# A change to a kernel

A Trainium2 kernel in raw Bass. Each change is traced through the code before it is run; then its result is given, and at the end why.

## The inputs

From the reference program:

~~~python
D_MODEL = 1024
BATCH = 1
SEQ = 128
DEPTH = 2
DEC_BATCH = 1
DEC_SEQ = 256
PAST_LEN = 128
GRID_W = 64
BRANCH_W = 512
N_BRANCH = 4
H_M = 4
DK_M = 128
DV_M = 128
H_D = 4
DQK_D = 64
DV_D = 128
H_G = 4
DK_G = 64
DV_G = 128
GATE_RANK = 16
GLA_TAU = 16.0
CONV_W = 31
N_GROUPS = 4
EXPERTS_PER_GROUP = 4
TOP_K = 2
D_EXPERT = 512
CHUNK = 64
QBLOCK = 128
ROPE_BASE = 10000.0
EPS = 1e-6
N_MOD = 6
IN_SIZES = (H_M * DK_M, H_M * DK_M, H_M * DV_M, H_M * DV_M, 2 * H_M, 2 * H_M,
            H_D * 2 * DQK_D, H_D * 2 * DQK_D, H_D * DV_D,
            H_G * DK_G, H_G * DK_G, H_G * DV_G, 2 * GATE_RANK, H_G * DV_G,
            BRANCH_W, BRANCH_W,
            N_BRANCH * D_MODEL)
N_IN = sum(IN_SIZES)
kernel_name = 'hybrid_mlstm_diffattn_gla_conv_hmoe_dit_step'
~~~

The reference program's inputs, by name, type and shape:

~~~text
x_prompt: float32 [1, 128, 1024]
x_sample: float32 [1, 256, 1024]
c: float32 [1, 1024]
cache_diff_k: float32 [1, 2, 128, 4, 128]
cache_diff_v: float32 [1, 2, 128, 4, 128]
state_mlstm_C: float32 [1, 2, 2, 4, 128, 128]
state_mlstm_n: float32 [1, 2, 2, 4, 128]
state_mlstm_m: float32 [1, 2, 2, 4]
state_gla_S: float32 [1, 2, 2, 4, 64, 128]
c_ctx: float32 [1024]
w_mod: float32 [2, 1024, 6144]
b_mod: float32 [2, 6144]
norm1: float32 [2, 1024]
w_in: float32 [2, 1024, 10288]
b_m_i: float32 [2, 8]
b_m_f: float32 [2, 8]
lam_q1: float32 [2, 64]
lam_k1: float32 [2, 64]
lam_q2: float32 [2, 64]
lam_k2: float32 [2, 64]
w_gla_up: float32 [2, 2, 16, 256]
b_gla_gate: float32 [2, 2, 256]
w_dw: float32 [2, 31, 512]
conv_ln_g: float32 [2, 512]
conv_ln_b: float32 [2, 512]
hnorm_m: float32 [2, 512]
hnorm_d: float32 [2, 512]
hnorm_g: float32 [2, 512]
w_branch: float32 [2, 4, 512, 1024]
w_out: float32 [2, 1024, 1024]
norm2: float32 [2, 1024]
w_group_router: float32 [2, 1024, 4]
w_expert_router: float32 [2, 1024, 16]
w_e1: float32 [2, 4, 4, 1024, 512]
w_e3: float32 [2, 4, 4, 1024, 512]
w_e2: float32 [2, 4, 4, 512, 1024]
final_norm: float32 [1024]
~~~

## The kernel

This version passes the check below. Parts that the changes do not touch are left out, as marked.

~~~python
import math
from contextlib import ExitStack
import concourse.bass as bass
from concourse import mybir
F32 = mybir.dt.float32
ACT = mybir.ActivationFunctionType
ALU = mybir.AluOpType
AX = mybir.AxisListType
P = 128
D = 1024
DEPTH = 2
SEQ = 128
DEC = 256
T = SEQ + DEC
NT = T // P
KD = D // P
W = 512
H = 4
DK_M, DQK, DK_G, DV = 128, 64, 64, 128
CW = 31
PAD = CW // 2
UPAD = PAD + SEQ + PAD + DEC + PAD
NG, EPG, DE = 4, 4, 512
# ... lines 24 to 29 stand in the diff
MASKED = -1e30
GR, CA, CB, GQK, DQ, DKK, MO, MQ, MK = range(9)
NCH = 9
NTOK = 3
NMOD = 12
# ... lines 35 to 37 left out
for _n, _w in (("norm1", KD), ("norm2", KD), ("bmod", 6 * KD), ("taps", 4 * CW), ("ln_g", 4), ("ln_b", 4),
               ("hn_m", 4), ("hn_d", 4), ("hn_g", 4), ("lam", 4), ("b_i", 1), ("b_f", 1), ("m0", 1),
               ("router", KD * 20), ("w_up", 512),
               ("S0", 2 * 2 * P), ("C0", 2 * H * (DV + 1)), ("k_cache", H * P), ("v_cache", H * P)):
    PAR[_n] = (_c, _c + _w)
    _c += _w
NPAR = _c
NEARLY = KD * (P + 32)
# ... lines 46 to 52 stand in the diff
NCST = _c
def tok(t):
    return slice(t * P, (t + 1) * P)
CTX, LAT = slice(0, SEQ), slice(SEQ, T)
class Signal:
    def __init__(self, sem, per_layer, credit=0):
        self.sem, self.per_layer, self.credit = sem, per_layer, credit
    def at(self, layer, k):
        return layer * self.per_layer + (k + self.credit)
class Chain:
    def __init__(self, engine, sem, per_layer):
        self.engine, self.sem, self.per_layer, self.n = engine, sem, per_layer, 0
        self.layer = 0
    def step(self, instruction):
        instruction.then_inc(self.sem, 1)
# ... lines 68 to 74 stand in the diff
    with ExitStack() as ctx:
        def sb(name, shape):
            return ctx.enter_context(nc.sbuf_tensor(name, shape, F32))
        def sig(name, per_layer, credit=0):
            return Signal(ctx.enter_context(nc.semaphore(name)), per_layer, credit)
        psum = [ctx.enter_context(nc.psum_tensor(f"psum{i}", [P, 1024], F32)) for i in range(4)]
        def bank(b):
            return psum[b // 2][:, (b % 2) * 512:(b % 2) * 512 + 512]
# ... lines 83 to 85 left out
        pc_flat = sb("pc", [P, NCH * 4 * T])
        pc = pc_flat[:, :].rearrange("p (s c t) -> p s c t", s=NCH, c=4)
        ring = [r[:, :] for r in ring]
        ring += [pc_flat[:, i * 4096:(i + 1) * 4096] for i in range(3)]
        merged = pc_flat[:, MQ * 4 * T:(MQ + 2) * 4 * T].rearrange("p (k t) -> p k t", k=KD)
        mva = sb("mva", [P, NT, H, DV + 1])
        dv = sb("dv", [P, NT, W])
        gv = sb("gv", [P, NT, W])
# ... lines 94 to 96 left out
        scrA, scrB = scr[:, 0:4 * T], scr[:, 4 * T:8 * T]
# ... lines 98 to 120 left out
        ident, ones = cc("ident"), cc("ones")
# ... lines 122 to 126 left out
        S0 = pp("S0").rearrange("p (d a n) -> p d a n", d=2, a=2)
# ... lines 128 to 133 left out
        lev = [cc("lev_f"), cc("lev_b")]
        tri = [cc("tri_f"), cc("tri_b")]
        neg = [cc("neg_f"), cc("neg_b")]
# ... lines 137 to 139 left out
        m_exp = [scrA[:, i * 512:(i + 1) * 512] for i in range(2)]
        m_s = [scrB[:, i * 512:(i + 1) * 512] for i in range(2)]
        free = CB * 4 * T
        m_x = pc_flat[:, free:free + 4 * (DV + 1)].rearrange("p (a n) -> p a n", a=2)
        m_nd = pc_flat[:, free + 516:free + 516 + 3 * (DV + 1)].rearrange("p (a n) -> p a n", a=3)
        kstate = pc_flat[:, free + 904:free + 1032]
        st_out = pc_flat[:, free + 1032:free + 1032 + DV + 1]
        cmean = scrB[:, 0:T]
# ... lines 148 to 164 stand in the diff
        d_wt = scr[:, 1920:2304]
        x_h = scr[:, 0:1024].rearrange("p (k n) -> p k n", k=KD)
        x_y = scr[:, 1024:2048]
        x_s, x_g = scr[:, 2048:2560], scr[:, 2560:3072]
        yflat = ytok[:, :, :].rearrange("p t n -> p (t n)")
        x_gT = yflat[:, 0:512]
        x_p = yflat[:, 512:896].rearrange("p (t n) -> p t n", t=NT)
        x_pw = yflat[:, 896:1280].rearrange("p (t n) -> p t n", t=NT)
        x_pT = [pc_flat[:, 12288 + i * T:12288 + (i + 1) * T] for i in range(2)]
        htok = [dv, gv]
        wb = ytok[:, 0, 0:T]
        e_t = scrA.rearrange("p (a t) -> p a t", a=4)
# ... lines 177 to 235 left out
        lame_ready = sig("lame_ready", 1)
        ga_ready = sig("ga_ready", 1)
        la_done = sig("la_done", 1)
        la_exp = sig("la_exp", 1)
# ... lines 240 to 255 stand in the diff
        gs_done = sig("gla_state_done", 4)
        gs_copied = sig("gla_state_copied", 8)
        go_copied = sig("gla_o_copied", 4)
        conv_acc = sig("conv_acc", 1)
# ... lines 260 to 317 left out
        def _(sp):
            sp.dma_start(cst[:, :], cst_d).then_inc(loaded.sem, 16)
            sp.dma_start(xT[:, :, :], x_d).then_inc(loaded.sem, 16)
            def fill(slot, src, l, k):
                sp.dma_start(ring[slot], src).then_inc(slot_in[slot].sem, 16)
            def rearr(a):
                return a.rearrange("a p n -> (a p) n")
            with sp.Fori(0, DEPTH) as l:
# ... lines 326 to 353 left out
                sp.dma_start(ko_d[bass.ds(l, 1)].rearrange("a p h n -> (a p) h n"), pc[:, DKK, :, CTX]).then_inc(outs.sem, 16)
                sp.wait_ge(tok_copied.sem, tok_copied.at(l, 9))
                sp.dma_start(rearr(vo_d[bass.ds(l, 1)]), dv[:, 0, :]).then_inc(outs.sem, 16)
# ... lines 357 to 363 left out
                for n in range(8):
                    sp.wait_ge(gs_copied.sem, gs_copied.at(l, n + 1))
# ... lines 366 to 376 left out
                def expert_fill(e, par_, j):
                    src = we13_d[bass.ds(l * 32 + e * 2 + j, 1)] if j < 2 else we2_d[bass.ds(l * 16 + e, 1)]
# ... lines 379 to 391 left out
                sp.sem_inc(spill_asked.sem, 1)
                spilled = sp.value_load(spill[0:1, 0:1], min_val=0, max_val=1)
                with sp.If(spilled > 0):
                    def spill_fill(e, p, j):
                        src = we13_d[bass.ds(l * 32 + e * 2 + j, 1)] if j < 2 else we2_d[bass.ds(l * 16 + e, 1)]
                        sp.dma_start(ring[3 * p + j], rearr(src)).then_inc(sp_slot[3 * p + j].sem, 16)
# ... lines 398 to 408 left out
                with sp.Else():
                    for s in sp_slot:
                        sp.sem_inc(s.sem, s.per_layer)
# ... lines 412 to 415 left out
        def _(pe):
# ... lines 417 to 427 left out
            with pe.Fori(0, DEPTH) as l:
# ... lines 429 to 490 left out
                def m_front(i):
# ... lines 492 to 505 left out
                    for n, (s, t) in enumerate(((0, 0), (1, 1), (2, 2), (off_s, off_t))):
                        mm = pe.matmul(Q[:, n * P:(n + 1) * P], k[:, tok(s)], q[:, tok(t)], start=True, stop=True,
                                       skip_group_check=True)
                    mm.then_inc(qk_done.sem, 1)
                def m_back(i):
# ... lines 511 to 518 left out
                    for t in range(NT):
                        two = t == off_t
                        pe.matmul(V[:, t * N:(t + 1) * N], S[:, tok(t)], mva[:, t, h, :], start=True, stop=not two,
                                  skip_group_check=True)
# ... lines 523 to 550 left out
                def d_scores(u):
# ... lines 552 to 554 left out
                    B = bank(u % 2)
                    half = slice(64 * c, 64 * c + 64)
# ... lines 557 to 559 left out
                    else:
                        pe.matmul(B[:, 0:DEC], q, pc[half, DKK, h, LAT], start=True, stop=True)
                        mm = pe.matmul(B[:, DEC:T], q, k_cache[half, h, :], start=True, stop=True,
                                       skip_group_check=True)
# ... lines 564 to 587 left out
                for t in range(NT):
                    mm = pe.matmul(bank(4 + t), gaT[0:33, tok(t)], w_up, start=True, stop=True)
# ... lines 590 to 592 left out
                for u in range(4):
                    pair, d = divmod(u, 2)
                    if u >= 2:
                        pe.wait_ge(g_ready.sem, g_ready.at(l, u - 1))
                    B = bank(u % 2)
                    lc = slice(d * 256 + pair * P, d * 256 + pair * P + P)
                    near, far = (1, 2) if d == 0 else (2, 1)
                    pe.matmul(B[:, CTX], la[:, 0, lc], tri[d], start=True, stop=True)
                    pe.matmul(B[:, tok(near)], la[:, near, lc], tri[d], start=True, stop=True, skip_group_check=True)
# ... lines 602 to 646 stand in the diff
                    mm = pe.matmul(bank(6)[:, 0:T], ones, pc[:, CA, c, :], start=c == 0, stop=c == 3)
                mm.then_inc(conv_sum.sem, 1)
                pe.wait_ge(conv_sq.sem, conv_sq.at(l, 1))
                for c in range(4):
                    mm = pe.matmul(bank(7)[:, 0:T], ones, e_t[:, c, :], start=c == 0, stop=c == 3)
# ... lines 652 to 692 left out
                for n in range(6):
                    half, t = divmod(n, 3)
# ... lines 695 to 703 left out
                for s in range(NT):
                    mm = pe.matmul(bank(7)[:, NT * NE:(NT + 1) * NE], ones, sel[:, s, :], start=s == 0, stop=s == NT - 1,
                                   skip_group_check=True)
# ... lines 707 to 756 left out
                pe.sem_inc(spill_asked.sem, 1)
# ... lines 758 to 795 left out
                with pe.Else():
                    for s in (rtt_done, wb_done, ab_done, y_done):
                        pe.sem_inc(s.sem, s.per_layer)
# ... lines 799 to 801 left out
        def _(ac):
# ... lines 803 to 808 left out
            ac.sem_inc(ch_copied.sem, 2)
            ac.sem_inc(tok_copied.sem, 2)
            ac.sem_inc(gate_sig.sem, 2)
            ac.wait_ge(loaded.sem, 32)
            ac.activation(small[:, 0:16], cc("cond"), ACT.Exp, scale=-1.0).then_inc(setup_s.sem, 1)
# ... lines 814 to 817 left out
            def inverse_rms(l, n):
# ... lines 819 to 821 left out
                ac.activation(rstd[:, :], rstd[:, :], ACT.Exp, scale=-0.5).then_inc(rstd_ready.sem, 1)
            def norm(l, which):
# ... lines 824 to 826 left out
                for k in range(KD):
                    ac.wait_ge(xn_ready.sem, l * 16 + (8 * which + k + 1))
                    for c, cols_ in enumerate((CTX, LAT)):
                        o = ac.activation(hT[:, k, cols_], hT[:, k, cols_], ACT.Identity,
                                          scale=amp[:, which, k, c:c + 1],
                                          bias=mod[:, 24 * which + k, c:c + 1])
                o.then_inc(h_ready.sem, 1)
            def finish(l, b):
# ... lines 835 to 837 left out
                ac.activation(small[:, 12:24], small[:, 12:24], ACT.Exp, scale=-0.5).then_inc(fin_rs.sem, 1)
# ... lines 839 to 844 left out
            with ac.Fori(0, DEPTH) as l:
# ... lines 846 to 860 left out
                ac.activation(pc[:, CB, :, :], pc[:, CB, :, :], ACT.Sigmoid).then_inc(cb_sig.sem, 1)
                with ac.Fori(1, NCH // RING) as i:
                    ch_copy(l, i)
                for j in range(NTOK):
                    for t in range(NT):
                        g = j * 3 + t
                        ac.wait_ge(tok_done.sem, tok_done.at(l, g + 1))
                        B = bank(2 + g % 2)
# ... lines 869 to 874 left out
                ac.activation(small[:, 42:44], bank(7)[:, 256:258], ACT.Exp).then_inc(lame_ready.sem, 1)
# ... lines 876 to 907 left out
                for i in range(8):
                    ac.wait_ge(st_done.sem, st_done.at(l, i + 1))
                    ac.wait_ge(outs.sem, l * outs.per_layer + 16 * (4 + i))
                    ac.activation(st_out, bank(0)[:, 0:DV + 1], ACT.Copy).then_inc(st_copied.sem, 1)
# ... lines 912 to 928 left out
                for t in range(NT):
                    chain.step(ac.activation(scrB[:, t * 512:(t + 1) * 512], bank(4 + t), ACT.Abs))
                chain.settle()
                chain.step(ac.activation(scrB, scrB, ACT.Exp, scale=-1.0))
                chain.settle()
                ac.activation(scrB, scrB, ACT.Ln, bias=ones[:, 0:1]).then_inc(la_exp.sem, 1)
                for u in range(4):
                    ac.wait_ge(g_done.sem, g_done.at(l, u + 1))
# ... lines 937 to 967 stand in the diff
                            ac.activation(ytok[:, :, head * P:(head + 1) * P],
                                          bank(4 + hh)[:, 0:T].rearrange("p (t n) -> p t n", t=NT), ACT.Copy)\
                              .then_inc(go_copied.sem, 1)
                finish(l, 2)
                ac.wait_ge(conv_mean.sem, conv_mean.at(l, 1))
                ac.wait_ge(outs.sem, l * outs.per_layer + outs.per_layer)
                ac.activation(e_t[:, :, :], pc[:, CA, :, :], ACT.Square).then_inc(conv_sq.sem, 1)
                ac.wait_ge(conv_sum.sem, conv_sum.at(l, 2))
                chain.step(ac.activation(rstd[:, :], bank(7)[:, 0:T], ACT.Ln, scale=1.0 / W, bias=eps[:, 0:1]))
                chain.settle()
                ac.activation(rstd[:, :], rstd[:, :], ACT.Exp, scale=-0.5).then_inc(conv_rs.sem, 1)
                ac.wait_ge(conv_n.sem, conv_n.at(l, 1))
                for c in range(4):
                    chain.step(ac.activation(pc[:, CB, c, :], pc[:, CB, c, :], ACT.Identity,
                                             scale=pp("ln_g")[:, c:c + 1], bias=pp("ln_b")[:, c:c + 1]))
                chain.settle()
                ac.activation(pc[:, CB, :, :], pc[:, CB, :, :], ACT.Silu).then_inc(conv_done.sem, 1)
# ... lines 985 to 990 left out
                for t in range(NT):
# ... lines 992 to 995 left out
                    ac.activation(rt[:, 105:106], rt[:, 105:106], ACT.Exp).then_inc(rt_exp.sem, 1)
                def copy_gathered(x):
                    ac.wait_ge(xh_done.sem, l * (NE + 1) + x + 1)
                    ac.activation(scr[:, 0:1024], psum[0][:, :], ACT.Copy).then_inc(xh_ready.sem, 1)
                copy_gathered(0)
                ac.wait_ge(pt_done.sem, pt_done.at(l, 1))
                ac.activation(x_pT[0], bank(7)[:, 0:T], ACT.Copy).then_inc(pt_ready.sem, 1)
                with ac.Fori(0, NE // 2) as i:
                    for p in range(2):
# ... lines 1005 to 1008 left out
                        ac.activation(x_gT, bank(4), ACT.Copy).then_inc(xgt_ready.sem, 1)
# ... lines 1010 to 1014 left out
                        ac.activation(x_pT[1 - p], bank(7)[:, 0:T], ACT.Copy).then_inc(pt_ready.sem, 1)
                ac.wait_ge(spill_known.sem, spill_known.at(l, 1))
                ac.sem_inc(spill_asked.sem, 1)
                spilled = ac.value_load(spill[0:1, 0:1], min_val=0, max_val=1)
                with ac.If(spilled > 0):
                    with ac.Fori(0, NE // 2) as i:
                        for p in range(2):
                            ac.wait_ge(wb_done.sem, l * 16 + i * 2 + (p + 1))
                            ac.wait_ge(gu_ready.sem, l * 64 + i * 8 + (4 * p + 4))
                            ac.activation(wb, bank(6)[:, 0:T], ACT.Copy).then_inc(wb_ready.sem, 1)
# ... lines 1025 to 1028 left out
                with ac.Else():
                    for s in (wb_ready, a_exp):
                        ac.sem_inc(s.sem, s.per_layer)
# ... lines 1032 to 1035 left out
            ac.activation(rstd[:, :], bank(0)[:, 0:T], ACT.Ln, scale=1.0 / D, bias=eps[:, 0:1]).then_inc(final_s.sem, 1)
            ac.wait_ge(final_s.sem, 1)
            ac.activation(rstd[:, :], rstd[:, :], ACT.Exp, scale=-0.5).then_inc(final_s.sem, 1)
        @block.vector
        def _(ve):
            chain = Chain(ve, dve_chain, DVE_STEPS)
            for s, n in ((params_free, 1), (mod_used, 1), (merged_s, 2), (out_used, 2), (ht_copied, 2), (back_used, 2), (gu_ready, 4), (y_used, 2)):
                ve.sem_inc(s.sem, n)
# ... lines 1044 to 1049 left out
            ve.sem_inc(x_ready.sem, 1)
            ve.wait_ge(setup_s.sem, 1)
            ve.tensor_scalar(small[:, 0:16], small[:, 0:16], 1.0, None, ALU.add).then_inc(setup_s.sem, 1)
# ... lines 1053 to 1061 left out
            def step(o):
                chain.step(o)
# ... lines 1064 to 1068 left out
            def finish_sums(l, b):
# ... lines 1070 to 1076 left out
                ve.tensor_tensor(yv, yv, small[:, 12:24].rearrange("p (a b) -> p a b", b=1)
                                 .to_broadcast([P, 12, P]), ALU.mult).then_inc(fin_n.sem, 1)
            with ve.Fori(0, DEPTH) as l:
# ... lines 1080 to 1121 left out
                for d in range(2):
                    rs, last = slice(32 * d, 32 * d + 4), SEQ - 1 if d == 0 else 0
# ... lines 1124 to 1135 left out
                for j in range(CW):
                    for c in range(4):
                        for first, g in ((0, CTX), (PAD, LAT)):
                            src = upad[:, c, g.start + first + j:g.stop + first + j]
                            dst = pc[:, CA, c, g]
# ... lines 1141 to 1215 left out
                for n in range(8):
# ... lines 1217 to 1222 left out
                    ve.tensor_tensor(v, v, scr[:, 0:DEC], ALU.add).then_inc(rot_used.sem, 1)
                    ve.wait_ge(rot_used.sem, rot_used.at(l, n + 1))
                def d_weights(v):
# ... lines 1226 to 1238 left out
                    ve.scalar_tensor_tensor(d_w[:, 0:nk], dp[:, 0, 0:nk], small[:, 32:33], dp[:, 1, 0:nk],
                                            ALU.mult, ALU.subtract).then_inc(dw_ready.sem, 1)
# ... lines 1241 to 1264 left out
                for h in range(H):
                    o = ve.tensor_scalar(pc[:, DQ, h, :], bank(h)[:, 0:T], small[:, 36 + h:37 + h], None, ALU.mult)
                o.then_inc(fin_done.sem, 1)
                ve.wait_ge(la_exp.sem, la_exp.at(l, 1))
                for t in range(NT):
                    o = ve.scalar_tensor_tensor(la[:, t, :], bank(4 + t), 0.0, scrB[:, t * 512:(t + 1) * 512],
                                                ALU.min, ALU.subtract)
                o.then_inc(la_ready.sem, 1)
# ... lines 1273 to 1329 stand in the diff
                for h in range(H):
                    o = ve.scalar_tensor_tensor(pc[:, GR, h, :], bank(h)[:, 0:T], pp("hn_g")[:, h:h + 1],
                                                pc[:, GR, h, :], ALU.mult, ALU.mult)
                o.then_inc(fin_done.sem, 1)
# ... lines 1334 to 1336 left out
                ve.tensor_tensor(pc[:, CA, :, :], pc[:, CA, :, :],
                                 cmean.rearrange("p (a b) -> p a b", a=1).to_broadcast([P, 4, T]),
                                 ALU.subtract).then_inc(conv_mean.sem, 1)
                ve.wait_ge(conv_mean.sem, conv_mean.at(l, 1))
                ve.wait_ge(conv_rs.sem, conv_rs.at(l, 1))
                ve.tensor_tensor(pc[:, CB, :, :], pc[:, CA, :, :],
                                 rstd[:, :].rearrange("p (a b) -> p a b", a=1).to_broadcast([P, 4, T]),
                                 ALU.mult).then_inc(conv_n.sem, 1)
                step(ve.memset(merged[:, :, :], 0.0))
                with ve.Fori(0, 4) as i:
                    for n in range(8):
# ... lines 1348 to 1354 left out
                        ve.tensor_tensor(merged[:, n, :], merged[:, n, :], gg, ALU.add).then_inc(merged_s.sem, 1)
# ... lines 1356 to 1364 left out
                ve.sem_inc(x_ready.sem, 1)
# ... lines 1366 to 1378 left out
                for t in range(NT):
# ... lines 1380 to 1382 left out
                    ve.tensor_scalar(rt[:, 100:104], gl, best, None, ALU.subtract).then_inc(rt_step.sem, 1)
# ... lines 1384 to 1396 left out
                    ve.tensor_tensor(rt[:, 105:106], v2, v1, ALU.subtract).then_inc(rt_step.sem, 1)
# ... lines 1398 to 1415 left out
                for n in range(6):
                    half, t = divmod(n, 3)
                    ve.wait_ge(ht_done.sem, l * 6 + n + 1)
                    ve.tensor_copy(htok[half][:, t, :], bank(2 + n % 2)).then_inc(ht_copied.sem, 1)
# ... lines 1420 to 1428 left out
                        ve.tensor_scalar(x_p[:, t, :], cc("slots"), rk[:, t, bass.ds(x, 1)], None, ALU.is_equal)
                        o = ve.tensor_scalar(x_pw[:, t, :], cc("slots"), rk[:, t, bass.ds(x, 1)],
                                             rw[:, t, bass.ds(x, 1)], ALU.is_equal, ALU.mult)
# ... lines 1432 to 1446 left out
                ve.sem_inc(spill_asked.sem, 1)
                spilled = ve.value_load(spill[0:1, 0:1], min_val=0, max_val=1)
                with ve.If(spilled > 0):
# ... lines 1450 to 1456 left out
                    ve.tensor_scalar(wm, wT, ident[0:NE, 0:1], None, ALU.mult).then_inc(wm_ready.sem, 1)
# ... lines 1458 to 1468 left out
                            ve.tensor_scalar(wm, wT, cst[0:NE, bass.ds(i * 2 + (p + 1 + CST["ident"][0]), 1)], None,
                                             ALU.mult).then_inc(wm_ready.sem, 1)
# ... lines 1471 to 1477 left out
                with ve.Else():
                    ve.wait_ge(back_used.sem, l * 128 + (128 + 2))
                    for s in (sp_free, sp_rw, wT_ready, wm_ready, e_x, gu_ready, y_used):
                        ve.sem_inc(s.sem, s.per_layer)
                ve.wait_ge(y_used.sem, l * 128 + (128 + 2))
                ve.sem_inc(x_ready.sem, 1)
                ve.sem_inc(params_free.sem, 1)
# ... lines 1485 to 1491 left out
                o = ve.tensor_scalar(hT[:, k, :], hT[:, k, :], cc("final")[:, k:k + 1], None, ALU.mult)
# ... lines 1493 to 1500 left out
def _constants(inputs):
    import numpy as np
    c = np.zeros((P, NCST), np.float32)
    def put(name, v):
        c[:, CST[name][0]:CST[name][1]] = np.asarray(v, np.float32).reshape(P, -1)
    s, t = np.arange(P)[:, None], np.arange(P)[None, :]
    put("ident", s == t)
    put("swap", (s // 64 == t // 64) & (s % 32 == t % 32) & (s != t))
    n_freq = DQK // 4
    inv = 10000.0 ** (-np.arange(n_freq, dtype=np.float32) / n_freq)
    r, col = np.divmod(np.arange(DEC), 64)
    ang = np.concatenate([r[:, None] * inv, col[:, None] * inv], axis=1).astype(np.float32)
    part = np.arange(P)
    put("cos", np.cos(ang).T[part % 32])
    put("sin", np.sin(ang).T[part % 32] * np.where(part % 64 < 32, -1.0, 1.0)[:, None])
    put("tri_f", (s <= t) / 16.0)
    put("tri_b", (s >= t) / 16.0)
    put("sixteenth", np.full((P, P), 1 / 16.0))
# ... lines 1519 to 1530 stand in the diff
    lam = [0.8 - 0.6 * math.exp(-0.3 * l) for l in range(DEPTH)]
    put("lam_init", np.tile(lam, (P, 1)))
    put("one_less", np.tile([1.0 - v for v in lam], (P, 1)))
    put("final", inputs["final_norm"].reshape(KD, P).T)
    put("cond", np.stack([inputs["c_ctx"].reshape(KD, P).T, inputs["c"][0].reshape(KD, P).T], axis=2))
    return c
def _parameters(inputs, l):
    import numpy as np
    a = np.zeros((P, NPAR), np.float32)
# ... lines 1540 to 1605 left out
    return tuple(np.ascontiguousarray(v)[None] for v in out)
~~~

## The check

Each version is built for the chip and then run in the instruction-level simulator with its race detector on. The run must end, and the outputs must be finite and agree with the reference within bounds. A version can fail by a data race, a semaphore race, a deadlock, NaN or inf, wrong values, a read of memory that it has not written, or a refusal by the build. The simulator fills memory that was never written with NaN and refuses most reads of bytes that still belong to an earlier tile.

## Change 1, to the kernel above

~~~diff
--- before.py
+++ after.py
@@ -24,6 +24,8 @@
 NE = NG * EPG
 EPS = 1e-6
 LEVELS = 7
+SUB = 32
+NLEV = 6
 M_SCALE = DK_M ** -0.5
 D_SCALE = DQK ** -0.5
 G_SCALE = DK_G ** -0.5
@@ -46,7 +48,7 @@
 CST = {}
 _c = 0
 for _n, _w in (("ident", P), ("swap", P), ("cos", DEC), ("sin", DEC), ("tri_f", P), ("tri_b", P), ("ones", P),
-               ("neg_f", P), ("neg_b", P), ("lev_f", 8 * P), ("lev_b", 8 * P), ("sixteenth", P), ("slots", P), ("zero", 1), ("final", KD),
+               ("neg_f", P), ("neg_b", P), ("lev_f", NLEV * SUB), ("lev_b", NLEV * SUB), ("sixteenth", P), ("slots", P), ("zero", 1), ("final", KD),
                ("lam_init", DEPTH), ("one_less", DEPTH), ("order", NG), ("cond", KD * 2)):
     CST[_n] = (_c, _c + _w)
     _c += _w
@@ -68,7 +70,7 @@
         self.n += 1
     def settle(self, but=0):
         self.engine.wait_ge(self.sem, self.layer * self.per_layer + (self.n - but))
-ACT_STEPS, DVE_STEPS = 51, 556
+ACT_STEPS, DVE_STEPS = 45, 499
 def hybrid_step(nc, par_d, early_d, cst_d, x_d, wmod_d, wch_d, wtok_d, wgate_d, wbr_d, wout_d, we13_d, we2_d,
                 y_d, ko_d, vo_d, co_d, mo_d, so_d):
     nc.disable_value_cache = True
@@ -148,17 +150,24 @@
         mktok = scrB[:, 1024:1536].rearrange("p (h n) -> p h n", h=H)
         la = scrA.rearrange("p (t n) -> p t n", t=NT)
         gT = scrB.rearrange("p (u t) -> p u t", u=4)
-        g_x = pc_flat[:, MQ * 1536:MQ * 1536 + 896].rearrange("p (l t) -> p l t", l=LEVELS)
-        g_q = pc_flat[:, MQ * 1536 + 1024:MQ * 1536 + 2048].rearrange("p (l t) -> p l t", l=8)
-        g_k = pc_flat[:, MQ * 1536 + 2048:MQ * 1536 + 3072].rearrange("p (l t) -> p l t", l=8)
-        g_m = pc_flat[:, DKK * 1536:DKK * 1536 + 1024]
-        g_att = [pc_flat[:, DKK * 1536 + 1024 + i * 128:DKK * 1536 + 1152 + i * 128] for i in range(2)]
+        zA = pc_flat[:, MQ * 4 * T:MQ * 4 * T + LEVELS * T].rearrange("p (l t) -> p l t", l=LEVELS)
+        zB = pc_flat[:, CB * 4 * T:CB * 4 * T + 4 * T].rearrange("p (l t) -> p l t", l=4)
+        zC = mva[:, :, :, :].rearrange("p t h n -> p (t h n)")[:, 0:3 * T].rearrange("p (l t) -> p l t", l=3)
+        g_z = [[(range(7), zA)], [(range(4), zB), (range(4, 7), zC)]]
+        g_zl = [[zA[:, lv, :] for lv in range(7)],
+                [zB[:, lv, :] if lv < 4 else zC[:, lv - 4, :] for lv in range(7)]]
+        g_ca = pc_flat[:, MQ * 4 * T + LEVELS * T:MQ * 4 * T + LEVELS * T + 2 * P]
+        dv_flat = dv[:, :, :].rearrange("p t n -> p (t n)")
+        g_m = dv_flat[:, 0:6 * NLEV * SUB]
+        g_c = dv_flat[:, 6 * NLEV * SUB:6 * NLEV * SUB + 6 * SUB].rearrange("p (x t) -> p x t", x=6)
+        g_att = [pc_flat[:, DKK * 4 * T + d * 6 * P:DKK * 4 * T + (d + 1) * 6 * P].rearrange("p (x t) -> p x t", x=6)
+                 for d in range(2)]
         g_kd = scrA[:, 0:128]
         g_kt = scrA[:, 128:256]
         g_xx = scrA[:, 256:512]
         g_qx = scrA[:, 512:640]
         g_kx = scrA[:, 640:768]
-        g_qs = scrA[:, 768:1024]
+        g_qs = [scrA[:, 768:1024], scrA[:, 1152:1408]]
         g_so = scrA[:, 1024:1152]
         d_p = [scr[:, i * 768:i * 768 + 768].rearrange("p (c t) -> p c t", c=2) for i in range(2)]
         d_w = scr[:, 1536:1920]
@@ -240,16 +249,21 @@
         la_ready = sig("la_ready", 1)
         g_done = sig("g_done", 4)
         g_ready = sig("g_ready", 4)
-        gd_ready = sig("gd_ready", 12)
-        gx_ready = sig("gx_ready", 12)
-        gqk_ready = sig("gqk_ready", 12)
-        ga_done = sig("gla_scores_done", 24)
-        gatt_ready = sig("gatt_ready", 24)
+        gd_ready = sig("gla_differences", 4)
+        gx_ready = sig("gla_factors", 4)
+        gz_ready = sig("gla_scaled_q_k", 4)
+        ga_asked = sig("gla_scores_asked", 8)
+        ga_done = sig("gla_scores_done", 8)
+        gm_ready = sig("gla_masked", 16)
+        gsum_ready = sig("gla_level_sums", 4)
+        g64_copied = sig("gla_64_copied", 4)
+        g32_copied = sig("gla_32_copied", 4)
+        gatt_ready = sig("gla_scores_ready", 4)
         gcd_ready = sig("gcd_ready", 4)
         gcx_ready = sig("gcx_ready", 4)
         gcq_ready = sig("gcq_ready", 4)
         gc_done = sig("gla_cross_done", 8)
-        gc_copied = sig("gc_copied", 8)
+        gc_copied = sig("gc_copied", 4)
         go_done = sig("gla_o_done", 8)
         gs_t = sig("gla_state_t", 4)
         gs_tc = sig("gla_state_tc", 4)
@@ -602,45 +616,81 @@
                     pe.matmul(B[:, tok(far)], la[:, near, lc], cc("sixteenth"), start=True, stop=False, skip_group_check=True)
                     pe.matmul(B[:, tok(far)], la[:, far, lc], tri[d], start=False, stop=True, skip_group_check=True)\
                       .then_inc(g_done.sem, 1)
-                for pair in range(2):
-                    for d in range(2):
-                        u = pair * 2 + d
+                def scores(u):
+                    pair, d = divmod(u, 2)
+                    z = g_zl[u % 2]
+                    pe.wait_ge(gz_ready.sem, gz_ready.at(l, u + 1))
+                    def diagonal(t, column):
+                        for b in range(4):
+                            c = slice(t * P + SUB * b, t * P + SUB * b + SUB)
+                            for lv in range(NLEV):
+                                for hh in range(2):
+                                    r = slice(64 * hh, 64 * hh + 64)
+                                    if lv < NLEV - 1:
+                                        ks, qs = z[lv][r, c], z[lv][r, c]
+                                    else:
+                                        ks, qs = pc[r, GQK, 2 + pair, c], pc[r, GQK, pair, c]
+                                    o = column + lv * SUB
+                                    pe.matmul(psum[hh][SUB * b:SUB * b + SUB, o:o + SUB], ks, qs, start=True,
+                                              stop=True, skip_group_check=True)
+                    def beside(w, column):
                         for t in range(NT):
-                            n = u * 3 + t
-                            pe.wait_ge(gqk_ready.sem, gqk_ready.at(l, n + 1))
-                            for hh in range(2):
-                                A = psum[hh]
-                                rows_ = slice(64 * hh, 64 * hh + 64)
-                                for lv in range(8):
-                                    mm = pe.matmul(A[:, lv * P:(lv + 1) * P], g_k[rows_, lv, :], g_q[rows_, lv, :],
+                            for j in range(P // (2 * w)):
+                                s0 = 2 * w * j + (w if d else 0)
+                                t0 = 2 * w * j + (0 if d else w)
+                                for hh in range(2):
+                                    r = slice(64 * hh, 64 * hh + 64)
+                                    zw = z[5 if w == 32 else 6]
+                                    mm = pe.matmul(psum[hh][s0:s0 + w, column + t * w:column + t * w + w],
+                                                   zw[r, t * P + s0:t * P + s0 + w], zw[r, t * P + t0:t * P + t0 + w],
                                                    start=True, stop=True, skip_group_check=True)
-                                mm.then_inc(ga_done.sem, 1)
-                            if pair == 1 and d == 0 and t == 0:
-                                pe.wait_ge(go_copied.sem, go_copied.at(l, 2))
-                            for hh in range(2):
-                                head = pair * 2 + hh
-                                pe.wait_ge(gatt_ready.sem, gatt_ready.at(l, 2 * n + hh + 1))
-                                mm = pe.matmul(bank(4 + hh)[:, tok(t)], g_att[hh], gv[:, t, head * P:(head + 1) * P],
-                                               start=(d == 0 and t == 0), stop=False, skip_group_check=True)
-                        pe.wait_ge(gcq_ready.sem, gcq_ready.at(l, u + 1))
-                        tq, tk = (2, 1) if d == 0 else (1, 2)
-                        for hh in range(2):
-                            head = pair * 2 + hh
-                            rows_ = slice(64 * hh, 64 * hh + 64)
-                            if u * 2 + hh >= 1:
-                                pe.wait_ge(gc_copied.sem, gc_copied.at(l, u * 2 + hh))
-                            pe.matmul(bank(6)[:, 0:P], g_kx[rows_, :], g_qx[rows_, :], start=True, stop=True)\
-                              .then_inc(gc_done.sem, 1)
-                            for t in (1, 2):
-                                pe.matmul(bank(4 + hh)[:, tok(t)], g_qs[rows_, tok(t - 1)], S0[rows_, d, pair, :],
-                                          start=False, stop=False, skip_group_check=True)
-                            pe.wait_ge(gc_copied.sem, gc_copied.at(l, u * 2 + hh + 1))
-                            pe.matmul(bank(4 + hh)[:, tok(tq)], g_att[hh], gv[:, tk, head * P:(head + 1) * P],
-                                      start=False, stop=d == 1, skip_group_check=True).then_inc(go_done.sem, 1)
-                        pe.transpose(bank(7)[:, 0:P], g_kd, ident).then_inc(gs_t.sem, 1)
-                        pe.wait_ge(gs_tc.sem, gs_tc.at(l, u + 1))
-                        pe.matmul(bank(7)[:, 0:256], g_kt, gv[:, 0, pair * 256:pair * 256 + 256],
-                                  start=True, stop=True).then_inc(gs_done.sem, 1)
+                        return mm
+                    if u >= 1:
+                        pe.wait_ge(g32_copied.sem, g32_copied.at(l, u))
+                    pe.sem_inc(ga_asked.sem, 1)
+                    diagonal(0, 0)
+                    diagonal(1, NLEV * SUB)
+                    beside(32, 2 * NLEV * SUB).then_inc(ga_done.sem, 1)
+                    if u >= 1:
+                        pe.wait_ge(g64_copied.sem, g64_copied.at(l, u))
+                    pe.sem_inc(ga_asked.sem, 1)
+                    diagonal(2, 512)
+                    beside(64, 512 + NLEV * SUB).then_inc(ga_done.sem, 1)
+                scores(0)
+                for u in range(4):
+                    pair, d = divmod(u, 2)
+                    tq, tk = (2, 1) if d == 0 else (1, 2)
+                    pe.wait_ge(gcq_ready.sem, gcq_ready.at(l, u + 1))
+                    if u >= 1:
+                        pe.wait_ge(gc_copied.sem, gc_copied.at(l, u))
+                        pe.wait_ge(gs_copied.sem, gs_copied.at(l, 2 * u))
+                    for hh in range(2):
+                        r = slice(64 * hh, 64 * hh + 64)
+                        if hh:
+                            pe.wait_ge(gc_done.sem, gc_done.at(l, u * 2 + 1))
+                        pe.matmul(bank(6)[:, hh * P:(hh + 1) * P], g_kx[r, :], g_qx[r, :], start=True, stop=True,
+                                  skip_group_check=True).then_inc(gc_done.sem, 1)
+                    pe.transpose(bank(7)[:, 0:P], g_kd, ident).then_inc(gs_t.sem, 1)
+                    if u < 3:
+                        scores(u + 1)
+                    pe.wait_ge(gs_tc.sem, gs_tc.at(l, u + 1))
+                    pe.matmul(bank(7)[:, 0:256], g_kt, gv[:, 0, pair * 256:pair * 256 + 256],
+                              start=True, stop=True).then_inc(gs_done.sem, 1)
+                    if u == 2:
+                        pe.wait_ge(go_copied.sem, go_copied.at(l, 2))
+                    pe.wait_ge(gatt_ready.sem, gatt_ready.at(l, u + 1))
+                    pe.wait_ge(gc_copied.sem, gc_copied.at(l, u + 1))
+                    for hh in range(2):
+                        head = pair * 2 + hh
+                        r = slice(64 * hh, 64 * hh + 64)
+                        for t in range(NT):
+                            pe.matmul(bank(4 + hh)[:, tok(t)], g_att[d][:, hh * 3 + t, :], gv[:, t, head * P:(head + 1) * P],
+                                      start=(d == 0 and t == 0), stop=False, skip_group_check=True)
+                        for t in (1, 2):
+                            pe.matmul(bank(4 + hh)[:, tok(t)], g_qs[d][r, tok(t - 1)], S0[r, d, pair, :],
+                                      start=False, stop=False, skip_group_check=True)
+                        pe.matmul(bank(4 + hh)[:, tok(tq)], g_ca[:, hh * P:(hh + 1) * P], gv[:, tk, head * P:(head + 1) * P],
+                                  start=False, stop=d == 1, skip_group_check=True).then_inc(go_done.sem, 1)
                 finish_transposes(l, 2)
                 pe.wait_ge(conv_acc.sem, conv_acc.at(l, 1))
                 for c in range(4):
@@ -937,31 +987,62 @@
                     if u == 0:
                         ac.wait_ge(la_ready.sem, la_ready.at(l, 1))
                     ac.activation(gT[:, u, :], bank(u % 2)[:, 0:T], ACT.Copy).then_inc(g_ready.sem, 1)
-                for u in range(4):
-                    for t in range(NT):
-                        n = u * 3 + t
-                        ac.wait_ge(gd_ready.sem, gd_ready.at(l, n + 1))
-                        chain.step(ac.activation(g_x, g_x, ACT.Abs))
-                        chain.settle()
-                        ac.activation(g_x, g_x, ACT.Exp, scale=-1.0).then_inc(gx_ready.sem, 1)
+                def factors(u):
+                    ac.wait_ge(gd_ready.sem, gd_ready.at(l, u + 1))
+                    for _, z in g_z[u % 2]:
+                        chain.step(ac.activation(z, z, ACT.Abs))
+                    chain.settle()
+                    for _, z in g_z[u % 2]:
+                        o = ac.activation(z, z, ACT.Exp, scale=-1.0)
+                    o.then_inc(gx_ready.sem, 1)
+                def cross_factors(u):
                     ac.wait_ge(gcd_ready.sem, gcd_ready.at(l, u + 1))
                     chain.step(ac.activation(g_xx, g_xx, ACT.Abs))
                     chain.step(ac.activation(g_kd, g_kd, ACT.Abs))
                     chain.settle()
                     chain.step(ac.activation(g_xx, g_xx, ACT.Exp, scale=-1.0))
                     chain.step(ac.activation(g_kd, g_kd, ACT.Exp, scale=-1.0))
-                    ac.activation(g_qs, gT[:, u, LAT], ACT.Exp).then_inc(gcx_ready.sem, 1)
-                    for hh in range(2):
-                        ac.wait_ge(gc_done.sem, gc_done.at(l, u * 2 + hh + 1))
-                        ac.activation(g_att[hh], bank(6)[:, 0:P], ACT.Copy).then_inc(gc_copied.sem, 1)
+                    if u >= 2:
+                        ac.wait_ge(go_done.sem, go_done.at(l, 2 * u - 2))
+                    ac.activation(g_qs[u % 2], gT[:, u, LAT], ACT.Exp).then_inc(gcx_ready.sem, 1)
+                factors(0)
+                cross_factors(0)
+                for u in range(4):
+                    d = u % 2
+                    if u < 3:
+                        factors(u + 1)
+                    ac.wait_ge(gc_done.sem, gc_done.at(l, 2 * u + 2))
+                    if u >= 1:
+                        ac.wait_ge(go_done.sem, go_done.at(l, 2 * u))
+                    ac.activation(g_ca, bank(6)[:, 0:2 * P], ACT.Copy).then_inc(gc_copied.sem, 1)
                     ac.wait_ge(gs_t.sem, gs_t.at(l, u + 1))
+                    if u >= 1:
+                        ac.wait_ge(gs_done.sem, gs_done.at(l, u))
                     ac.activation(g_kt, bank(7)[:, 0:P], ACT.Copy).then_inc(gs_tc.sem, 1)
+                    att = g_att[d].rearrange("p (h t) n -> p h t n", h=2)
+                    for w, column, copied in ((32, 2 * NLEV * SUB, g32_copied), (64, 512 + NLEV * SUB, g64_copied)):
+                        for hh in range(2):
+                            ac.wait_ge(gm_ready.sem, gm_ready.at(l, u * 4 + (1 if w == 32 else 3) + hh))
+                            for j in range(P // (2 * w)):
+                                s0 = 2 * w * j + (w if d else 0)
+                                t0 = 2 * w * j + (0 if d else w)
+                                o = ac.activation(att[s0:s0 + w, hh, :, t0:t0 + w],
+                                                  psum[hh][s0:s0 + w, column:column + NT * w]
+                                                  .rearrange("p (t n) -> p t n", t=NT), ACT.Copy)
+                        o.then_inc(copied.sem, 1)
+                    ac.wait_ge(gsum_ready.sem, gsum_ready.at(l, u + 1))
+                    for b in range(4):
+                        r = slice(SUB * b, SUB * b + SUB)
+                        o = ac.activation(g_att[d][r, :, r], g_c[r, :, :], ACT.Copy)
+                    o.then_inc(gatt_ready.sem, 1)
+                    if u < 3:
+                        cross_factors(u + 1)
                     ac.wait_ge(gs_done.sem, gs_done.at(l, u + 1))
                     ac.wait_ge(outs.sem, l * outs.per_layer + 16 * (12 + 2 * u))
                     for hh in range(2):
                         ac.activation(g_so[64 * hh:64 * hh + 64, :], bank(7)[64 * hh:64 * hh + 64, hh * P:(hh + 1) * P],
                                       ACT.Copy).then_inc(gs_copied.sem, 1)
-                    if u % 2:
+                    if d:
                         for hh in range(2):
                             head = (u // 2) * 2 + hh
                             ac.wait_ge(go_done.sem, go_done.at(l, u * 2 + hh + 1))
@@ -1273,57 +1354,76 @@
                 step(ve.tensor_scalar(pc[:, GQK, 0:2, :], pc[:, GQK, 0:2, :], G_SCALE, None, ALU.mult))
                 ve.wait_ge(g_ready.sem, g_ready.at(l, 4))
                 ve.wait_ge(outs.sem, l * outs.per_layer + 16 * 12)
-                for u in range(4):
+                for d in range(2):
+                    step(ve.memset(g_att[d], 0.0))
+                def differences(u):
+                    for lv in range(LEVELS):
+                        w = 1 << lv
+                        sums = gT[:, u, :].rearrange("p (b w) -> p b w", w=2 * w)
+                        mid = w - 1 if u % 2 == 0 else w
+                        o = ve.tensor_tensor(g_zl[u % 2][lv].rearrange("p (b w) -> p b w", w=2 * w), sums,
+                                             sums[:, :, mid:mid + 1].to_broadcast([P, T // (2 * w), 2 * w]),
+                                             ALU.subtract)
+                    o.then_inc(gd_ready.sem, 1)
+                def scale(u):
                     pair, d = divmod(u, 2)
-                    q, k = pc[:, GQK, pair, :], pc[:, GQK, 2 + pair, :]
-                    for t in range(NT):
-                        n = u * 3 + t
-                        for lv in range(LEVELS):
-                            w = 1 << lv
-                            gv_ = gT[:, u, tok(t)].rearrange("p (b w) -> p b w", w=2 * w)
-                            mid = w - 1 if d == 0 else w
-                            o = ve.tensor_tensor(g_x[:, lv, :].rearrange("p (b w) -> p b w", w=2 * w), gv_,
-                                                 gv_[:, :, mid:mid + 1].to_broadcast([P, P // (2 * w), 2 * w]),
-                                                 ALU.subtract)
-                        o.then_inc(gd_ready.sem, 1)
-                        ve.wait_ge(gx_ready.sem, gx_ready.at(l, n + 1))
-                        if n >= 1:
-                            ve.wait_ge(ga_done.sem, ga_done.at(l, 2 * n))
-                        chain.settle()
-                        for dst, src in ((g_q, q), (g_k, k)):
-                            s3 = src[:, tok(t)].rearrange("p (a b) -> p a b", a=1).to_broadcast([P, LEVELS, P])
-                            step(ve.tensor_tensor(dst[:, 0:LEVELS, :], s3, g_x, ALU.mult))
-                            o = ve.tensor_copy(dst[:, LEVELS, :], src[:, tok(t)])
-                            if dst is g_q:
-                                step(o)
-                        o.then_inc(gqk_ready.sem, 1)
-                        for hh in range(2):
-                            ve.wait_ge(ga_done.sem, ga_done.at(l, 2 * n + hh + 1))
-                            chain.settle()
-                            if n >= 1:
-                                ve.wait_ge(gatt_ready.sem, gatt_ready.at(l, 2 * n + hh))
-                            step(ve.tensor_tensor(g_m, psum[hh][:, :], lev[d], ALU.mult))
-                            chain.settle()
-                            ve.tensor_reduce(g_att[hh], g_m.rearrange("p (l t) -> p t l", l=8), AX.X, ALU.add)\
-                              .then_inc(gatt_ready.sem, 1)
-                            ve.wait_ge(gatt_ready.sem, gatt_ready.at(l, 2 * n + hh + 1))
-                    ref = 2 * P - 1 if d == 0 else 2 * P
-                    last = SEQ - 1 if d == 0 else 0
-                    tq, tk = (2, 1) if d == 0 else (1, 2)
-                    if u >= 1:
-                        ve.wait_ge(go_done.sem, go_done.at(l, 2 * u))
-                        ve.wait_ge(gs_copied.sem, gs_copied.at(l, 2 * u))
+                    ve.wait_ge(gx_ready.sem, gx_ready.at(l, u + 1))
+                    for lv in range(LEVELS):
+                        w = 1 << lv
+                        z = g_zl[u % 2][lv].rearrange("p (b w) -> p b w", w=2 * w)
+                        for half, c in enumerate((2 + pair, pair) if d == 0 else (pair, 2 + pair)):
+                            s = slice(half * w, half * w + w)
+                            src = pc[:, GQK, c, :].rearrange("p (b w) -> p b w", w=2 * w)
+                            o = ve.tensor_tensor(z[:, :, s], src[:, :, s], z[:, :, s], ALU.mult)
+                    o.then_inc(gz_ready.sem, 1)
+                def cross_differences(u):
+                    ref = 2 * P - 1 if u % 2 == 0 else 2 * P
+                    last = SEQ - 1 if u % 2 == 0 else 0
                     gr = gT[:, u, :]
                     step(ve.tensor_tensor(g_xx, gr[:, LAT], gr[:, ref:ref + 1].to_broadcast([P, DEC]), ALU.subtract))
                     ve.tensor_tensor(g_kd, gr[:, CTX], gr[:, last:last + 1].to_broadcast([P, P]), ALU.subtract)\
                       .then_inc(gcd_ready.sem, 1)
+                differences(0)
+                cross_differences(0)
+                chain.settle()
+                scale(0)
+                for u in range(4):
+                    pair, d = divmod(u, 2)
+                    q, k = pc[:, GQK, pair, :], pc[:, GQK, 2 + pair, :]
+                    tq, tk = (2, 1) if d == 0 else (1, 2)
+                    if u < 3:
+                        if u >= 1:
+                            ve.wait_ge(ga_done.sem, ga_done.at(l, 2 * u))
+                        differences(u + 1)
                     ve.wait_ge(gcx_ready.sem, gcx_ready.at(l, u + 1))
                     step(ve.tensor_tensor(g_qx, q[:, tok(tq)], g_xx[:, tok(tq - 1)], ALU.mult))
                     step(ve.tensor_tensor(g_kx, k[:, tok(tk)], g_xx[:, tok(tk - 1)], ALU.mult))
                     step(ve.tensor_tensor(g_kd, k[:, CTX], g_kd, ALU.mult))
-                    ve.tensor_tensor(g_qs, q[:, LAT], g_qs, ALU.mult).then_inc(gcq_ready.sem, 1)
-                    ve.wait_ge(go_done.sem, go_done.at(l, 2 * u + 2))
+                    ve.tensor_tensor(g_qs[d], q[:, LAT], g_qs[d], ALU.mult).then_inc(gcq_ready.sem, 1)
+                    if u < 3:
+                        scale(u + 1)
+                    if u >= 1:
+                        ve.wait_ge(gsum_ready.sem, gsum_ready.at(l, u))
+                    gm = g_m.rearrange("p (h t n) -> p h t n", h=2, t=NT)
+                    for phase, (t0, t1, column) in enumerate(((0, 2, 0), (2, 3, 512))):
+                        mask = lev[d].rearrange("p (a n) -> p a n", a=1).to_broadcast([P, t1 - t0, NLEV * SUB])
+                        ve.wait_ge(ga_done.sem, ga_done.at(l, u * 2 + phase + 1))
+                        for hh in range(2):
+                            ve.tensor_tensor(gm[:, hh, t0:t1, :],
+                                             psum[hh][:, column:column + (t1 - t0) * NLEV * SUB]
+                                             .rearrange("p (t n) -> p t n", t=t1 - t0), mask, ALU.mult)\
+                              .then_inc(gm_ready.sem, 1)
+                    ve.wait_ge(gm_ready.sem, gm_ready.at(l, u * 4 + 4))
+                    if u >= 1:
+                        ve.wait_ge(gatt_ready.sem, gatt_ready.at(l, u))
+                    ve.tensor_reduce(g_c, g_m.rearrange("p (x l t) -> p x t l", x=6, l=NLEV), AX.X, ALU.add)\
+                      .then_inc(gsum_ready.sem, 1)
+                    if u < 3:
+                        ve.wait_ge(gc_done.sem, gc_done.at(l, 2 * u + 2))
+                        ve.wait_ge(gs_t.sem, gs_t.at(l, u + 1))
+                        cross_differences(u + 1)
                 ve.wait_ge(go_copied.sem, go_copied.at(l, 4))
+                step(ve.memset(mva[:, :, :, DV:DV + 1], 1.0))
                 finish_sums(l, 2)
                 ve.wait_ge(fin_t.sem, fin_t.at(l, 3))
                 chain.settle()
@@ -1519,12 +1619,13 @@
     put("ones", np.ones((P, P)))
     put("neg_f", np.where(s <= t, 0.0, MASKED))
     put("neg_b", np.where(s >= t, 0.0, MASKED))
-    for name, a, b in (("lev_f", s, t), ("lev_b", t, s)):
-        m = np.zeros((P, 8, P))
-        for lv in range(LEVELS):
+    i, j = s % SUB, np.arange(SUB)[None, :]
+    for name, a, b in (("lev_f", i, j), ("lev_b", j, i)):
+        m = np.zeros((P, NLEV, SUB))
+        for lv in range(NLEV - 1):
             w = 1 << lv
-            m[:, lv] = (s // (2 * w) == t // (2 * w)) & (a % (2 * w) < w) & (b % (2 * w) >= w)
-        m[:, LEVELS] = s == t
+            m[:, lv] = (i // (2 * w) == j // (2 * w)) & (a % (2 * w) < w) & (b % (2 * w) >= w)
+        m[:, NLEV - 1] = i == j
         put(name, m)
     put("slots", np.tile(np.arange(1, P + 1), (P, 1)))
     put("order", np.tile(np.arange(NG, 0, -1), (P, 1)))
~~~

### Trace

1. Hunks in order.
- `SUB = 32`, `NLEV = 6`; `lev_f`/`lev_b` shrink to 192 columns.
- Step constants become 45 and 499.
- Buffers: `zA` in MQ/MK, `zB` in CB, `zC` in `mva`, `g_ca` at the end of MK, `g_m`/`g_c` in `dv`, `g_att[d]` in DKK, two `g_qs` in scrA.
- Signals: new and recounted GLA semaphores.
- PE: `scores(u)` writes 32- and 64-wide blocks into `psum[hh]`; cross scores go to bank 6, state to bank 7, output to banks 4/5.
- ACT: `factors`, `cross_factors`, block copies into `g_att`.
- DVE: memsets, `differences`, `scale`, mask, reduce, `mva` ones column.
- Host: 32-wide level masks.

2. Step counts. ACT, old: 4·(3+4) = 28. New: `factors` 1+2+1+2 = 6, `cross_factors` 16, total 22; 51−6 = 45. DVE, old: per tile 3 steps plus 2 masks, 5·12 = 60, plus 4·4 = 16, total 76. New: 2 memsets, 4 differences, 12 products, 1 memset = 19; 556−57 = 499. Both constants agree.

3. Extents. `zA` takes 7·384 = 2688 of 3072 columns and `g_ca` 256 more, ending at 2944. `zB` fills CB's 1536. `zC` takes 1152 of 1548. `g_m` 1152 plus `g_c` 192 = 1344 ≤ 1536. `g_att` 2·768 fills DKK. `g_qs[1]` ends at 1408, clear of `g_so` (1024:1152). In PSUM, phase 0 ends at 384+96 = 480 < 512, and phase 1 at 704+192 = 896 < 1024. Every view is in bounds.

4. Matmul placement. In `diagonal`, the output starts at partitions 0, 32, 64, 96 and the operands at 0 or 64, with K = 64 and M = 32. The Trainium skill, "TensorE: Matmul & The Clock Gate", allows tile positions at 0/32/64/96. Row tile hh always writes `psum[hh]`, so the two row tiles use different banks. In bank 6, hh = 1 waits on `gc_done.at(l, u * 2 + 1)`. In banks 4/5 the `g_qs` matmul is a 64-row tile between full-array matmuls, one `r` per bank. `beside(32)` copies on ACT start at 0/64 (d = 0) or 32/96 (d = 1), each 32 wide; `beside(64)` starts at 0 or 64.

5. Can two engines meet in banks 0–3? The Trainium skill, "PSUM — Partial Sum Buffer", forbids two engines in one bank × quadrant, reads included. Phase 0 uses banks 0 and 2, phase 1 banks 1 and 3.
- DVE reads a phase after `ga_done.at(l, u * 2 + phase + 1)`.
- ACT reads `psum[hh]` after `gm_ready` reaches 4u+1+hh or 4u+3+hh, the DVE read of that very bank.
- PE rewrites after `g32_copied.at(l, u)` or `g64_copied.at(l, u)`, which follow both readers.
- `scores(0)` waits on `gz_ready` 1, which DVE raises after `g_ready.at(l, 4)`, so the `gT` copies out of banks 0/1 are done.
Each bank passes PE → DVE → ACT → PE.

6. Bank 7. The transpose of trip u ≥ 1 follows `gs_copied.at(l, 2 * u)`. The state matmul follows `gs_tc` u+1. The `g_kt` write follows `gs_done.at(l, u)`. Bank 6 is rewritten after `gc_copied.at(l, u)`, and `g_ca` after `go_done.at(l, 2 * u)`. These handoffs are ordered.

7. Reuse of z. In trip u, `differences(u + 1)` overwrites the z read by `scores(u − 1)`, after `ga_done.at(l, 2 * u)`, the last matmul of that call. ACT waits on `gd_ready`, `scale` on `gx_ready`, PE on `gz_ready`. The `G_SCALE` step is settled by `chain.settle()` before `scale(0)`, which also covers the two memsets.

8. First writes over older contents.
- `zB` covers `st_out` in CB, which a DMA reads. ACT refills `st_out` under `16 * (4 + i)` and `g_so` under `16 * (12 + 2 * u)`, so DMAs 5–12 drain `st_out`. DVE's `outs ≥ 16 * 12` precedes all z writes, the DKK memsets (`ko_d`) and the `dv` writes (`vo_d`).
- PE's reads of `upad`, `mva`, `dv` in earlier branches precede the `g_done` matmuls, which `g_ready` 4 follows.
- The `mva` ones memset follows `go_copied` 4, so `scores(3)` has finished with `zC`.
- CB is next written after `conv_rs`, later than all z reads. The lines that last read CB's sigmoid are left out.

9. Cross buffers. `cross_differences(u + 1)` rewrites `g_xx` and `g_kd` after `gc_done` 2u+2 and `gs_t` u+1; PE raised these after `gcq_ready` u+1, whose instruction follows the products reading `g_xx`. `g_qx`/`g_kx` of trip u+1 come later still. `g_qs[u % 2]` is written after `go_done` 2u−2, the end of trip u−2. `g_qs[0]` and the rest overwrite `la` after `g_ready` 4.

10. `g_m`, `g_c`, `g_att`. Masks wait on `gsum_ready.at(l, u)`. The reduce waits on `gm_ready` 4u+4 and `gatt_ready.at(l, u)`. ACT writes `g_att[d]` in trip u after its `go_done.at(l, 2 * u)` wait, which covers trip u−2's readers. For u = 0 it follows `gm_ready` 1, after the settled memsets. The diagonal copy and the beside copies write disjoint blocks. The unwritten triangle keeps its zeros because each d owns a buffer with a fixed pattern.

11. Deadlock, by hand. Start: DVE gd1, gcd1; ACT gx1, gcx1; DVE gz1; PE ga1, ga2. Trip 0: DVE gd2, gcq1, then waits gx2, which ACT gives at once; gz2, gm1–4, gsum1. PE gc1, gc2, gs_t1, then `scores(1)` needs g32_copied 1. ACT needs gc2, gs_t1, gm1–4, all available, gives both copies, gatt1, then `cross_factors(1)` needs gcd2, given by DVE after gc2 and gs_t1. PE gives gs_done1 and go1, go2. Trip 1: DVE gd3 needs ga2; ACT gx3; gcq2 needs gcx2; PE needs gs_copied 2, from ACT's trip 0. Masks need ga3, ga4, issued in PE's trip 0. At u = 2, PE waits go_copied 2, from ACT's trip 1 after go3, go4. Trip 3 skips the look-ahead. No cycle appears.

12. Semaphore counts per layer: gd, gx, gz 4; `ga_done` 8; `gm_ready` 16; copies 4; `gc_done` 8; `gc_copied` 4. Each has a single incrementing engine. `ga_asked` gets 8 sequencer increments and no printed wait, so no wait can be met wrongly.

13. Values. For d = 0 the first half of each block holds k·exp, the second q·exp; the mask `a % 2w < w`, `b % 2w ≥ w` keeps rows s in the first half and columns t in the second, same block. For d = 1 the halves and the mask swap, with `mid = w`. Levels 0–4 lie inside 32-blocks; slot 5 is raw k·q under `i == j`. z[5] and z[6] supply w = 32 and 64, with `s0` the k half. Masked-out products are finite since factors are ≤ 1. `g_c` index x = hh·3+t matches `g_att[d][:, hh * 3 + t, :]`. The masks read all 128 partitions, and all four b write them. Banks 4/5 get `start` once per pair, at d = 0, t = 0, which clears the bank's bits so later columns overwrite and then add.

14. Weighing. No fault was followed to a failure. The riskiest new access is PE rewriting banks 0–3 while DVE and ACT read them, closed by `pe.wait_ge(g32_copied.sem, g32_copied.at(l, u))` and its `g64_copied` twin. Residual risk lies in the CB and `mva` reuse against lines left out, and in the builder's handling of 32-wide outputs at partition 96. The forecast is a pass.

Verdict before the run: it passes the check (chance of passing: 66 in 100).

### Result

The version passed the check.

## Why change 1 passed

A near version failed with a data race:

~~~text
PsumBankConflict: PSUM bank conflict (core 0): PE WRITE(psum0) and the earlier PE WRITE(psum0) both use PSUM bank 0, partitions 0-31, and nothing orders them: the earlier instruction is PE instruction #808 and engine PE is only synchronized with PE instructions through #802. PSUM collision: two Tensor Engine matmuls from different row tiles (stationary operands at SBUF partitions 0 and 64, tiling mode 64x32) write the same PSUM bank quadrant (partitions 0-31 and 0-31) without ordering. The PE array runs different row tiles of one tiling mode concurrently; on trn2 this is NRT error 1004 (PSUM_COLLISION) at 4 or more fp32 columns per matmul and silently wrong sums at 1-2 columns.
[cut]
~~~

From that version to this one (the hunks that bear on the fault; 7 others are left out):

~~~diff
--- before.py
+++ after.py
@@ -621,33 +621,40 @@
                     z = g_zl[u % 2]
                     pe.wait_ge(gz_ready.sem, gz_ready.at(l, u + 1))
-                    for t in range(NT):
-                        if u >= 1:
-                            pe.wait_ge(g64_copied.sem, g64_copied.at(l, (u - 1) * 3 + t + 1))
-                            if t == 0:
-                                pe.wait_ge(g32_copied.sem, g32_copied.at(l, u))
-                        pe.sem_inc(ga_asked.sem, 1)
-                        for hh in range(2):
-                            r = slice(64 * hh, 64 * hh + 64)
-                            for b in range(4):
-                                c = slice(t * P + SUB * b, t * P + SUB * b + SUB)
-                                B = bank(t)[SUB * b:SUB * b + SUB]
-                                for lv in range(NLEV):
+                    def diagonal(t, column):
+                        for b in range(4):
+                            c = slice(t * P + SUB * b, t * P + SUB * b + SUB)
+                            for lv in range(NLEV):
+                                for hh in range(2):
+                                    r = slice(64 * hh, 64 * hh + 64)
                                     if lv < NLEV - 1:
                                         ks, qs = z[lv][r, c], z[lv][r, c]
                                     else:
                                         ks, qs = pc[r, GQK, 2 + pair, c], pc[r, GQK, pair, c]
-                                    o = hh * NLEV * SUB + lv * SUB
-                                    pe.matmul(B[:, o:o + SUB], ks, qs, start=True, stop=True, skip_group_check=True)
-                            for j in range(2):
-                                s0 = 64 * j + (32 if d else 0)
-                                t0 = 64 * j + (0 if d else 32)
-                                pe.matmul(bank(3)[s0:s0 + 32, (hh * 3 + t) * 32:(hh * 3 + t) * 32 + 32],
-                                          z[5][r, t * P + s0:t * P + s0 + 32], z[5][r, t * P + t0:t * P + t0 + 32],
-                                          start=True, stop=True, skip_group_check=True)
-                            s0, t0 = (64, 0) if d else (0, 64)
-                            mm = pe.matmul(bank(t)[s0:s0 + 64, 384 + hh * 64:384 + hh * 64 + 64],
-                                           z[6][r, t * P + s0:t * P + s0 + 64], z[6][r, t * P + t0:t * P + t0 + 64],
-                                           start=True, stop=True, skip_group_check=True)
-                        mm.then_inc(ga_done.sem, 1)
+                                    o = column + lv * SUB
+                                    pe.matmul(psum[hh][SUB * b:SUB * b + SUB, o:o + SUB], ks, qs, start=True,
+                                              stop=True, skip_group_check=True)
+                    def beside(w, column):
+                        for t in range(NT):
+                            for j in range(P // (2 * w)):
+                                s0 = 2 * w * j + (w if d else 0)
+                                t0 = 2 * w * j + (0 if d else w)
+                                for hh in range(2):
+                                    r = slice(64 * hh, 64 * hh + 64)
+                                    zw = z[5 if w == 32 else 6]
+                                    mm = pe.matmul(psum[hh][s0:s0 + w, column + t * w:column + t * w + w],
+                                                   zw[r, t * P + s0:t * P + s0 + w], zw[r, t * P + t0:t * P + t0 + w],
+                                                   start=True, stop=True, skip_group_check=True)
+                        return mm
+                    if u >= 1:
+                        pe.wait_ge(g32_copied.sem, g32_copied.at(l, u))
+                    pe.sem_inc(ga_asked.sem, 1)
+                    diagonal(0, 0)
+                    diagonal(1, NLEV * SUB)
+                    beside(32, 2 * NLEV * SUB).then_inc(ga_done.sem, 1)
+                    if u >= 1:
+                        pe.wait_ge(g64_copied.sem, g64_copied.at(l, u))
+                    pe.sem_inc(ga_asked.sem, 1)
+                    diagonal(2, 512)
+                    beside(64, 512 + NLEV * SUB).then_inc(ga_done.sem, 1)
                 scores(0)
                 for u in range(4):
@@ -660,7 +667,8 @@
                     for hh in range(2):
                         r = slice(64 * hh, 64 * hh + 64)
-                        mm = pe.matmul(bank(6)[:, hh * P:(hh + 1) * P], g_kx[r, :], g_qx[r, :], start=True, stop=True,
-                                       skip_group_check=True)
-                    mm.then_inc(gc_done.sem, 1)
+                        if hh:
+                            pe.wait_ge(gc_done.sem, gc_done.at(l, u * 2 + 1))
+                        pe.matmul(bank(6)[:, hh * P:(hh + 1) * P], g_kx[r, :], g_qx[r, :], start=True, stop=True,
+                                  skip_group_check=True).then_inc(gc_done.sem, 1)
                     pe.transpose(bank(7)[:, 0:P], g_kd, ident).then_inc(gs_t.sem, 1)
                     if u < 3:
~~~

The score matmuls are the exposed place. Each head hh takes its operands from `r = slice(64 * hh, 64 * hh + 64)`, so the two heads are different row tiles, and no wait separates them. The Trainium skill, "PSUM — Partial Sum Buffer", states that different row tiles may not use one bank at the same time, and that software must keep them apart; the message says the same.

The near version wrote both heads into `B = bank(t)[SUB * b:SUB * b + SUB]` at `o = hh * NLEV * SUB + lv * SUB`. At t = 0, b = 0 both heads hit bank 0, partitions 0-31, with K = 64 and M = 32. That matches the message: partitions 0 and 64, mode 64x32. Among the printed lines of that version, only these writes reach bank 0 in that mode: the other 32-wide blocks go to `bank(3)`, and the remaining write into `bank(t)` is 64 wide.

The passing version writes `psum[hh][SUB * b:SUB * b + SUB, o:o + SUB]`: head 0 in banks 0 and 1, head 1 in banks 2 and 3. `beside` does likewise. In bank 6 the heads still share a bank, and `pe.wait_ge(gc_done.sem, gc_done.at(l, u * 2 + 1))` orders them. The near version lacked that wait too, a likely second collision that its run did not report. Behaviour on a chip is not run.

The trace in hindsight. Step 4 decided it: "Row tile hh always writes `psum[hh]`", plus the bank 6 wait. Step 14 ranked PE's rewrite of banks 0–3 as riskiest; the near version failed on the row-tile rule instead.

Step 8 is false in "PE's reads of `upad`": the printed reader is DVE's convolution loop, `src = upad[:, c, ...]`. Step 8 also rested on left-out lines for the `outs` numbering and for CB's last readers; step 12's `ga_asked` remark covered printed waits only.

The pass settles, for the simulator, the CB and `mva` reuse and the builder's acceptance of 32-wide outputs at partition 96.

To carry over: when a change splits matmuls into operands starting at different SBUF partitions (here 0 and 64), check that row tiles of one tiling mode write different PSUM banks, or that a PE wait that can pass only after the earlier matmul has completed (`gc_done` or `gc_copied` here), or an explicit drain, separates their writes into a shared bank quadrant.
